# A change to a kernel

A Trainium2 kernel in Tile. Each change is traced through the code before it is run; then its result is given, and at the end why.

## The inputs

From the reference program:

~~~python
D_MODEL = 1024
BATCH = 1
SEQ = 1024
DEPTH = 1
DEC_BATCH = 8
DEC_SEQ = 16
PAST_LEN = 512
CHUNK = 64
LEFT_CHUNKS = 8
BAND = LEFT_CHUNKS * CHUNK
N_HEADS = 16
HEAD_DIM = 64
ATTN_WIDTH = N_HEADS * HEAD_DIM
ATTN_SCALE = HEAD_DIM ** -0.5
MAX_REL = 128
LRU_WIDTH = 1024
LRU_BLOCKS = 16
LRU_BLOCK = LRU_WIDTH // LRU_BLOCKS
CONV_W = 4
LRU_C = 8.0
PEER_HEADS = 8
N_KEYS = 128
N_EXPERTS = N_KEYS * N_KEYS
D_KEY = 256
HALF_KEY = D_KEY // 2
TOPK_HALF = 16
TOPK = 16
TOKEN_BLOCK = 128
EPS = 1e-6
NEG_INF = -1e30
IN_COLS = 3 * ATTN_WIDTH + 2 * LRU_WIDTH + 2 * D_MODEL
SPLITS = (ATTN_WIDTH, 2 * ATTN_WIDTH, 3 * ATTN_WIDTH, 3 * ATTN_WIDTH + LRU_WIDTH,
          3 * ATTN_WIDTH + 2 * LRU_WIDTH, 3 * ATTN_WIDTH + 2 * LRU_WIDTH + D_MODEL)
kernel_name = 'hybrid_stream_band_rglru_peer'
~~~

The reference program's inputs, by name, type and shape:

~~~text
x_prompt: float32 [1, 1024, 1024]
x_sample: float32 [8, 16, 1024]
cache_k: float32 [1, 8, 512, 16, 64]
cache_v: float32 [1, 8, 512, 16, 64]
state_conv: float32 [1, 8, 3, 1024]
state_lru: float32 [1, 8, 1024]
norm_mix: float32 [1, 1024]
w_in: float32 [1, 1024, 7168]
rel_table: float32 [1, 16, 257]
conv_w: float32 [1, 4, 1024]
conv_b: float32 [1, 1024]
lru_wr: float32 [1, 16, 64, 64]
lru_br: float32 [1, 1024]
lru_wi: float32 [1, 16, 64, 64]
lru_bi: float32 [1, 1024]
lru_lambda: float32 [1, 1024]
w_branch_attn: float32 [1, 1024, 1024]
w_branch_lru: float32 [1, 1024, 1024]
w_out: float32 [1, 1024, 1024]
norm_ffn: float32 [1, 1024]
peer_wq: float32 [1, 1024, 2048]
peer_keys1: float32 [1, 8, 128, 128]
peer_keys2: float32 [1, 8, 128, 128]
peer_u: float32 [1, 16384, 1024]
peer_v: float32 [1, 16384, 1024]
norm_final: float32 [1024]
~~~

## The kernel

This version passes the check below. Parts that the changes do not touch are left out, as marked.

~~~python
from collections import deque
from contextlib import ExitStack
import numpy as np
import concourse.bass as bass
import concourse.tile as tile
from concourse import mybir
from concourse._compat import with_exitstack
F32 = mybir.dt.float32
U32 = mybir.dt.uint32
I32 = mybir.dt.int32
U16 = mybir.dt.uint16
F32R = mybir.dt.float32r
F16 = mybir.dt.float16
BF16 = mybir.dt.bfloat16
ACTF = mybir.ActivationFunctionType
ALU = mybir.AluOpType
AX = mybir.AxisListType
D = 1024
KT = 8
NPB = 8
SB = 8
NB = 9
TT = NB * 128
NH = 16
EPS = 1e-6
NEG = -1e30
LOW = -3e38
GELU_A = 0.044715
# ... lines 29 to 41 stand in the diff
@with_exitstack
def kernel_body(ctx, tc, a):
    nc = tc.nc
# ... lines 45 to 51 stand in the diff
    sm_p = ctx.enter_context(tc.tile_pool(name="sm", bufs=4))
    dr_p = ctx.enter_context(tc.tile_pool(name="dr", bufs=1, space=bass.MemoryType.DRAM))
    ps_p = ctx.enter_context(tc.tile_pool(name="ps_p", bufs=2, space=bass.MemoryType.PSUM))
# ... lines 55 to 63 stand in the diff
    nc.sync.dma_start(far_s, a["far_s"])
    iota = const.tile([128, 128], F16, name="iota")
    P.iota(iota, pattern=[[1, 128]], base=0, channel_multiplier=0, allow_small_or_imprecise_dtypes=True)
    xr_last = const.tile([128, 8, 3], F32, name="xr_last")
    h_last = const.tile([128, 8], F32, name="h_last")
    V.memset(xr_last, 0.0)
    V.memset(h_last, 0.0)
    st_conv = const.tile([128, 8, 8, 3], F32, name="st_conv")
    nc.sync.dma_start(st_conv, a["st_conv"])
    st_lru = const.tile([128, 8, 8], F32, name="st_lru")
    nc.sync.dma_start(st_lru, a["st_lru"])
    conv_s = const.tile([128, 8, 8, 3], F32, name="conv_s")
    lru_s = const.tile([128, 8, 8], F32, name="lru_s")
    hb = const.tile([128, 2, 8], F32, name="hb")
    V.tensor_scalar(hb, par[:, B_R:B_I + 1, :], 0.5, None, op0=ALU.mult)
    sp = const.tile([128, 8], F32, name="sp")
    t0 = const.tile([128, 8], F32, name="sp0")
    t1 = const.tile([128, 8], F32, name="sp1")
    t2 = const.tile([128, 8], F32, name="sp2")
    lam = par[:, LAM, :]
    V.tensor_scalar(t0, lam, -1.0, None, op0=ALU.mult)
    V.tensor_tensor(t1, lam, t0, op=ALU.min)
    S.activation(t1, t1, ACTF.Exp)
    V.tensor_scalar(t2, t1, 2.0, None, op0=ALU.add)
    V.reciprocal(t2, t2)
    V.tensor_tensor(t1, t1, t2, op=ALU.mult)
    V.tensor_tensor(t2, t1, t1, op=ALU.mult)
    V.memset(sp, 1.0 / 17.0)
    for n in (15, 13, 11, 9, 7, 5, 3, 1):
        V.tensor_tensor(sp, sp, t2, op=ALU.mult)
        V.tensor_scalar(sp, sp, 1.0 / n, None, op0=ALU.add)
    V.scalar_tensor_tensor(sp, t1, 2.0, sp, op0=ALU.mult, op1=ALU.mult)
    V.scalar_tensor_tensor(sp, t0, 0.0, sp, op0=ALU.max, op1=ALU.add)
    sp4 = const.tile([128, 8], F32, name="sp4")
    V.tensor_scalar(sp4, sp, 4.0, None, op0=ALU.mult)
    sp4n = const.tile([128, 8], F32, name="sp4n")
    V.tensor_scalar(sp4n, sp, -4.0, None, op0=ALU.mult)
    xt_d = {b: dr_p.tile([128, D], F32, name=f"xt_d{b}") for b in range(NB)}
    s_d = {b: dr_p.tile([8, 128, 2, 128], F32, name=f"s_d{b}") for b in range(NB)}
    e_d = {b: dr_p.tile([128, 128], I32, name=f"e_d{b}") for b in GATHER}
# ... lines 104 to 113 stand in the diff
        V.tensor_tensor(q, r, r, op=ALU.mult)
        V.tensor_tensor(q, q, m, op=ALU.mult)
        V.tensor_scalar(q, q, -0.5, 1.5, op0=ALU.mult, op1=ALU.add)
        V.tensor_tensor(r, r, q, op=ALU.mult)
        return r
    def ssq(x, junk, q_=""):
        ss = sm_p.tile([128, 1], F32, name="ss" + q_)
        S.activation(junk, x, ACTF.Square, accum_out=ss)
        return ss
    def split(hi, lo, src, eng):
# ... lines 124 to 129 stand in the diff
        if hi is None:
# ... lines 131 to 137 stand in the diff
        T.matmul(out, r32(lh), r32(rh), start=first, stop=False)
        T.matmul(out, r32(lh), r32(rl), start=False, stop=False)
        T.matmul(out, r32(ll), r32(rh), start=False, stop=last)
    def proj(src, x, Tn):
        hi, lo = load_split(src)
        ps = ps_p.tile([128, Tn], F32, name="pp", tag="pp")
        for k in range(KT):
            mm3(ps, (hi[:, k, :], lo[:, k, :]), (x[:, 0, k, 0:Tn], x[:, 1, k, 0:Tn]), k == 0, k == KT - 1)
        return ps
    def transpose_in(x, dst, c0):
        pt = ps_s.tile([128, 8, 128], F32, name="tr", tag="S")
        for k in range(8):
            T.transpose(pt[:, k, :], x[:, k * 128:(k + 1) * 128], ident)
        split(dst[:, 0, :, c0:c0 + 128], dst[:, 1, :, c0:c0 + 128], pt, V)
    fill = deque()
    def tick(n=1):
# ... lines 154 to 160 stand in the diff
        Tp = len(pb) * 128
        samp = SB in blocks
        due = [0.0]
        def scr(shape, name, dt=F32):
            return mp["s"].tile(shape, dt, name=name, tag="s")
        def pair(name):
            return mp["big"].tile([128, 2, KT, Tn], F32, name=name, tag="big")
        def pj(src, x):
            ps = proj(src, x, Tn)
            due[0] += rate
            while due[0] >= 1.0:
                due[0] -= 1.0
                tick()
            return ps
        xn = pair("xn")
        gain = w_p.tile([128, D], F32, name="gain", tag="raw", bufs=RAW_BUFS)
        nc.sync.dma_start(gain, a["norm_mix"].to_broadcast([128, D]))
        for i, b in enumerate(blocks):
            x = w_p.tile([128, D], F32, name="x", tag="hi")
            nc.sync.dma_start(x, a["x"][b])
            xs = w_p.tile([128, D], F32, name="xs", tag="lo")
            r = rstd_of(ssq(x, xs))
            V.scalar_tensor_tensor(xs, x, r, gain, op0=ALU.mult, op1=ALU.mult)
            transpose_in(xs, xn, i * 128)
        ol = pair("ol")
        def lru_in(c):
            ps = pj(a["w_in"][CX + c], xn)
            bd = mp["b"].tile([128, 2, 128], F32, name="bd")
            nc.sync.dma_start(bd, a["lru_bd"][c])
            xr = scr([128, 3 + Tn], "xr")
            xc = scr([128, Tn], "xc")
            V.tensor_copy(xr[:, 0:3], xr_last[:, c, :])
            S.copy(xr[:, 3:3 + Tp], ps[:, 0:Tp])
            if samp:
                xq = sm_p.tile([128, 8, 19], F32, name="xq", bufs=1)
                V.tensor_copy(xq[:, :, 0:3], st_conv[:, c])
                S.copy(xq[:, :, 3:19], ps[:, Tp:Tn].rearrange("p (s t) -> p s t", s=8))
            V.tensor_copy(xr_last[:, c, :], xr[:, Tp:Tp + 3])
            V.tensor_scalar(xc[:, 0:Tp], xr[:, 0:Tp], par[:, CW0, c:c + 1], par[:, C_B, c:c + 1],
                            op0=ALU.mult, op1=ALU.add)
            for i in range(1, 4):
                V.scalar_tensor_tensor(xc[:, 0:Tp], xr[:, i:i + Tp], par[:, CW0 + i, c:c + 1], xc[:, 0:Tp],
                                       op0=ALU.mult, op1=ALU.add)
            if samp:
                V.tensor_copy(conv_s[:, c], xq[:, :, 16:19])
                xcs = xc[:, Tp:Tn].rearrange("p (s t) -> p s t", s=8)
                V.tensor_scalar(xcs, xq[:, :, 0:16], par[:, CW0, c:c + 1], par[:, C_B, c:c + 1],
                                op0=ALU.mult, op1=ALU.add)
                for i in range(1, 4):
                    V.scalar_tensor_tensor(xcs, xq[:, :, i:i + 16], par[:, CW0 + i, c:c + 1], xcs,
                                           op0=ALU.mult, op1=ALU.add)
            return bd, xc
# ... lines 213 to 223 left out
        def lru_gates(c, bd, xc, gb):
            pr = ps_p.tile([128, Tn], F32, name="pp", tag="pp")
            T.matmul(pr, bd[:, 0, :], xc, start=True, stop=True)
            tr = scr([128, Tn], "tr")
            S.activation(tr, pr, ACTF.Tanh, scale=0.5, bias=hb[:, 0, c:c + 1])
            pi = ps_p.tile([128, Tn], F32, name="pp", tag="pp")
            T.matmul(pi, bd[:, 1, :], xc, start=True, stop=True)
            ti = scr([128, Tn], "ti")
            S.activation(ti, pi, ACTF.Tanh, scale=0.5, bias=hb[:, 1, c:c + 1])
            av = scr([128, Tn], "av")
            S.activation(av, tr, ACTF.Exp, scale=sp4n[:, c:c + 1], bias=sp4n[:, c:c + 1])
            S.activation(tr, tr, ACTF.Tanh, scale=sp4[:, c:c + 1], bias=sp4[:, c:c + 1])
            V.scalar_tensor_tensor(xc, ti, 1.0, xc, op0=ALU.add, op1=ALU.mult)
            S.activation(ti, av, ACTF.Square)
            V.scalar_tensor_tensor(tr, ti, 1.0, tr, op0=ALU.add, op1=ALU.mult)
            S.activation(tr, tr, ACTF.Sqrt)
            V.scalar_tensor_tensor(xc, xc, 0.5, tr, op0=ALU.mult, op1=ALU.mult)
            h = ti
            V.tensor_tensor_scan(h[:, 0:Tp], av[:, 0:Tp], xc[:, 0:Tp], h_last[:, c:c + 1],
                                 op0=ALU.mult, op1=ALU.add)
            V.tensor_copy(h_last[:, c:c + 1], h[:, Tp - 1:Tp])
            if samp:
                bs = xc[:, Tp:Tn].rearrange("p (s t) -> p s t", s=8)[:, :, 0:1]
                as_ = av[:, Tp:Tn].rearrange("p (s t) -> p s t", s=8)[:, :, 0:1]
                ah = sm_p.tile([128, 8, 1], F32, name="ah")
                V.tensor_tensor(ah, as_, st_lru[:, c].unsqueeze(2), op=ALU.mult)
                V.tensor_tensor(bs, bs, ah, op=ALU.add)
                V.memset(as_, 0.0)
                V.tensor_tensor_scan(h[:, Tp:Tn], av[:, Tp:Tn], xc[:, Tp:Tn], 0.0,
                                     op0=ALU.mult, op1=ALU.add)
                V.tensor_copy(lru_s[:, c].unsqueeze(2),
# ... lines 255 to 263 stand in the diff
            tg = scr([128, Tn], "tg")
            S.activation(tg, pg, ACTF.Tanh, scale=0.5)
            return tg
        tgs = deque([gate(CGR), gate(CGR + 1)])
        for c in range(KT):
            tg = tgs.popleft()
            pm = pj(a["w_bl"][c], ol)
            V.scalar_tensor_tensor(tg, tg, 1.0, pm, op0=ALU.add, op1=ALU.mult)
            nc.sync.dma_start(mr_d[c], tg)
            if c + 2 < KT:
                tgs.append(gate(CGR + c + 2))
        oa = pair("oa")
        w0 = max(0, blocks[0] - 4)
        nprev = blocks[0] - w0
        q_d = dr_p.tile([8, 128, 128], F32, name="q_d") if samp else None
        def softmax(s, n, bias, near):
# ... lines 280 to 283 left out
            V.tensor_tensor(sn, sn, bias, op=ALU.add)
            mx = sm_p.tile([128, 1], F32, name="mx")
            V.tensor_reduce(out=mx, in_=sv, axis=AX.XY if n > 512 else AX.X, op=ALU.max, negate=True)
            p = scr([128, n], "p")
            sm = sm_p.tile([128, 1], F32, name="sum")
            S.activation(p.rearrange("p (a c) -> p a c", a=2) if n > 512 else p, sv, ACTF.Exp, bias=mx,
                         accum_out=sm)
            V.reciprocal(sm, sm)
            S.activation(p, p, ACTF.Copy, scale=sm)
            return p
        def turn(s, p, n):
            pT = scr([128, n // 128, 128], "pT")
            nk = n // 128
            for m in range(2 if nk > 4 else 1):
                n0, n1 = 4 * m, min(4 * m + 4, nk)
# ... lines 299 to 302 left out
        def qkv(hp, st):
            c0 = nprev * 128
            def q_():
# ... lines 306 to 310 left out
                st["b"] = bias = mp["b"].tile([128, 2, 256], F32, name="bias")
# ... lines 312 to 322 left out
            def k_():
                st["k"] = kT = mp["kv"].tile([128, nprev + nb, 128], F32, name="kT")
# ... lines 325 to 330 left out
            def v_():
                st["v"] = vv = mp["kv"].tile([128, nprev + nb, 128], F32, name="vv")
# ... lines 333 to 338 left out
                pt = ps_p.tile([128, 4, 128], F32, name="tr", tag="pp")
# ... lines 340 to 345 left out
        def prompt_unit(hp, st, i, b, e):
# ... lines 347 to 353 left out
                s = ps_s.tile([128, 2, 512], F32, name="S", tag="S")
# ... lines 355 to 362 left out
            def second(pT):
                if e == 0:
                    po_of[hp, i] = ps_p.tile([128, 128], F32, name="pp", tag="pp")
                po = po_of[hp, i]
# ... lines 367 to 373 left out
        held = {}
        def sample_unit(hg, sq):
            def load():
                if sq == 0:
                    held["k"] = mp["b"].tile([128, 4, 128], F32, name="kns", tag="kns", bufs=1)
                    nc.sync.dma_start(held["k"], a["k_all"][SB, hg * 4:hg * 4 + 4].rearrange("h c t -> c h t"))
                    held["v"] = mp["b"].tile([128, 4, 128], F32, name="vns", tag="vns", bufs=1)
                    nc.sync.dma_start(held["v"], a["v_all"][SB, :, hg * 4:hg * 4 + 4, :])
                    held["q"] = mp["b"].tile([128, 4, 128], F32, name="qs", tag="qs", bufs=1)
                    nc.sync.dma_start(held["q"], q_d[hg * 4:hg * 4 + 4].rearrange("h c t -> c h t"))
                    held["b"] = mp["b"].tile([128, 128], F32, name="bs1", tag="bs1", bufs=1)
# ... lines 385 to 397 left out
                s = ps_s.tile([128, 2, 512], F32, name="S", tag="S")
# ... lines 399 to 406 left out
            vns = {}
            def second(pT):
                po = ps_p.tile([128, 128], F32, name="pp", tag="pp")
# ... lines 410 to 418 left out
                pt = ps_p.tile([128, 4, 2, 16], F32, name="tr", tag="pp")
# ... lines 420 to 426 left out
        late = deque()
# ... lines 428 to 442 left out
        st = {}
        for f in qkv(0, st):
            f()
        for hp in range(8):
            units = [prompt_unit(hp, st, i, b, e) for i, b in enumerate(pb) for e in range(2)]
            if samp and hp >= 4:
                units += [sample_unit(0, 2 * (hp - 4)), sample_unit(0, 2 * (hp - 4) + 1)]
            st = {}
            more = deque(qkv(hp + 1, st) if hp < 7 else [gate_a(c) for c in range(2 if samp else KT)])
            n = len(more)
            for i, u in enumerate(units):
                k = (n * (i + 1)) // len(units) - (n * i) // len(units)
                step(u, [more.popleft() for _ in range(k)])
        if samp:
            for sq in range(8):
                step(sample_unit(1, sq), [gate_a(sq)] if sq >= 2 else ())
        while late:
            step(None)
        mg = pair("mg")
        for c in range(KT):
            tg = scr([128, Tn], "tg")
            nc.sync.dma_start(tg, tg_d[c])
            mr = scr([128, Tn], "mr")
            nc.sync.dma_start(mr, mr_d[c])
            pm = pj(a["w_ba"][c], oa)
# ... lines 468 to 493 stand in the diff
            qs = []
            for hf in range(2):
                pq = pj(a["wq"][2 * h + hf], xt2)
                q = scr([128, Tn], "pq")
                S.copy(q, pq)
                qs.append(q)
# ... lines 500 to 515 stand in the diff
        def head(h):
            def go():
                if h == 0:
                    st["v"] = tk.tile([128, 2, 8, 16], F32, name="val")
                    st["i"] = tk.tile([128, 2, 8, 16], U16, name="idx")
                sc = tk.tile([128, 2, 128], F32, name="sc", bufs=2)
                nc.sync.dma_start(sc, s_d[b][h])
                for hf in range(2):
                    v, ix = st["v"][:, hf], st["i"][:, hf]
                    V.max(v[:, h, 0:8], sc[:, hf, :])
                    V.max_index(ix[:, h, 0:8], v[:, h, 0:8], sc[:, hf, :])
                    V.match_replace(sc[:, hf, :], v[:, h, 0:8], sc[:, hf, :], LOW)
                    V.max(v[:, h, 8:16], sc[:, hf, :])
                    V.max_index(ix[:, h, 8:16], v[:, h, 8:16], sc[:, hf, :])
            return go
        def candidates():
            v1, v2 = st["v"][:, 0], st["v"][:, 1]
            st["c"] = cand = tk.tile([128, 8, 64], F32, name="cand")
            for dst, a0, na, nbb in ((0, 0, 1, 16), (16, 1, 3, 8), (40, 4, 4, 4), (56, 8, 8, 1)):
                V.tensor_tensor(
                    cand[:, :, dst:dst + na * nbb].rearrange("p h (a b) -> p h a b", a=na),
                    v1[:, :, a0:a0 + na].unsqueeze(3).to_broadcast([128, 8, na, nbb]),
                    v2[:, :, 0:nbb].unsqueeze(2).to_broadcast([128, 8, na, nbb]), op=ALU.add)
            st["ts"] = tk.tile([128, 8, 16], F32, name="ts")
            st["tp"] = tk.tile([128, 8, 16], U32, name="tp")
        def pick(h0):
            def go():
                ts, tp, cand = st["ts"], st["tp"], st["c"]
                for h in range(h0, h0 + 4):
                    V.max(ts[:, h, 0:8], cand[:, h, :])
                    V.max_index(tp[:, h, 0:8], ts[:, h, 0:8], cand[:, h, :])
                    V.match_replace(cand[:, h, :], ts[:, h, 0:8], cand[:, h, :], LOW)
                    V.max(ts[:, h, 8:16], cand[:, h, :])
                    V.max_index(tp[:, h, 8:16], ts[:, h, 8:16], cand[:, h, :])
            return go
        def ranks():
            tpf = st["tp"].rearrange("p h k -> p (h k)")
            pf = tk.tile([128, 128], F32, name="pf")
            V.tensor_copy(pf, tpf)
            m1 = tk.tile([128, 128], F32, name="m1")
            m2 = tk.tile([128, 128], F32, name="m2")
            m3 = tk.tile([128, 128], F32, name="m3")
            V.tensor_scalar(m1, pf, 16.0, None, op0=ALU.is_ge)
# ... lines 559 to 565 stand in the diff
                V.tensor_scalar(tf, m1, float(c1), float(c0), op0=ALU.mult, op1=ALU.add)
                V.scalar_tensor_tensor(tf, m2, float(c2), tf, op0=ALU.mult, op1=ALU.add)
                V.scalar_tensor_tensor(out, m3, float(c3), tf, op0=ALU.mult, op1=ALU.add)
            comb(sh, 15, -8, -4, -3)
            V.tensor_tensor(sh, tpf, sh, op=ALU.bitwise_and)
            V.tensor_copy(rb, sh)
            comb(sh, 4, -1, -1, -2)
            V.tensor_tensor(sh, tpf, sh, op=ALU.logical_shift_right)
            comb(ra, 0, -1, -5, -42)
            V.tensor_tensor(ra, ra, sh, op=ALU.add)
        def lookup(hf):
            def go():
                rk = st["ra"] if hf == 0 else st["rb"]
                xf = tk.tile([128, 8, 16], F32, name=f"xf{hf}", tag=f"m{1 + 2 * hf}")
# ... lines 580 to 586 stand in the diff
                    V.tensor_tensor(oh, oh, xf[:, 4 * q:4 * q + 4].unsqueeze(2).to_broadcast([128, 4, 16, 16]),
                                    op=ALU.mult)
                    V.tensor_reduce(out=res[:, 4 * q:4 * q + 4, :], in_=oh, axis=AX.X, op=ALU.add)
            return go
        def weights():
            ts = st["ts"]
            ii = [st["e", hf].rearrange("p h k -> p (h k)") for hf in range(2)]
            g = tk.tile([128, 8, 16], F32, name="gd", tag="pf")
            V.tensor_tensor(g, ts, ts[:, :, 0:1].to_broadcast([128, 8, 16]), op=ALU.subtract)
            S.activation(g, g, ACTF.Exp)
            sm = tk.tile([128, 8], F32, name="gs")
            V.tensor_reduce(out=sm, in_=g, axis=AX.X, op=ALU.add)
            V.reciprocal(sm, sm)
# ... lines 600 to 661 stand in the diff
        n0 = 4 * DENSE.index(b)
        st = {}
        def part(c, t4):
            def go():
                if c == 0 and t4 == 0:
                    st["t"] = gp["st"].tile([128, 4, 128], F32, name="tab")
                    nc.sync.dma_start(st["t"], tab_d[b])
# ... lines 669 to 690 stand in the diff
        xt2 = dp["x"].tile([128, 2, KT, Td], F32, name="xd")
        accs = []
        for i, b in enumerate(DENSE):
            x = w_p.tile([128, D], F32, name="xt", tag="lo")
            nc.sync.dma_start(x, xt_d[b])
            transpose_in(x, xt2, i * 128)
            acc = dp["x"].tile([128, D], F32, name=f"acc{i}")
            nc.sync.dma_start(acc, x2_d[b])
            accs.append(acc)
        def u_phase(e, gt):
            tick(2)
            ps = ps_p.tile([128, Td], F32, name="pp", tag="pp")
            hi, lo = load_split(a["peer_ut"][e])
            for k in range(KT):
                mm3(ps, (hi[:, k, :], lo[:, k, :]), (xt2[:, 0, k, :], xt2[:, 1, k, :]), k == 0, k == KT - 1)
            wh = dp["w"].tile([128, Td], F32, name="wh")
            wl = dp["w"].tile([128, Td], F32, name="wl")
            w = dp["w"].tile([128, Td], F32, name="wf", bufs=1)
            S.activation(w, ps, ACTF.Gelu_apprx_tanh)
            w3 = w.rearrange("p (c t) -> p c t", t=32)
            V.tensor_tensor(w3, w3, gt[:, :, e % ECH, :], op=ALU.mult)
            split(wh, wl, w, V)
            return wh, wl
        def load_v(e):
            vh = dp["v"].tile([128, D], F32, name="vh")
            vl = dp["v"].tile([128, D], F32, name="vl")
            return load_split(a["peer_v"][e], vh, vl, (128, D))
        def load_g(c):
# ... lines 719 to 734 stand in the diff
        for c in range(nch):
            for e in range(c * ECH + 1, (c + 1) * ECH):
                ws.append(u_phase(e, gt))
                vs.append(load_v(e))
            nxt = []
# ... lines 740 to 746 stand in the diff
            out = w_p.tile([128, D], F32, name="yo", tag="hi")
            finish(b, accs[i], out)
# ... lines 749 to 774 stand in the diff
    nc.sync.dma_start(a["lru_s"], lru_s)
def layout(inp):
    f = np.float32
    inp = {k: np.asarray(v) for k, v in inp.items()}
    def wt(w):
        n = w.shape[1] // 128
        return np.ascontiguousarray(w.reshape(8, 128, n, 128).transpose(2, 1, 0, 3))
    def pc(v):
# ... lines 783 to 793 stand in the diff
    i = np.arange(128)[:, None]
    j = np.arange(256)[None, :]
    bias = tab[:, np.clip(i + 128 - j, -128, 128) + 128]
    bias[:, 0:64, 192:256] = NEG
    d["bias_p"] = np.ascontiguousarray(bias)
    rows = np.arange(128)
    hl, qi = rows // 16, rows % 16
    heads = np.stack([hg * 8 + hl for hg in range(2)])
    d["far_s"] = np.ascontiguousarray(tab[heads, 256].T)
    kpos = 384 + np.arange(128)
    ix = np.clip(512 + qi[:, None] - kpos[None, :], -128, 128) + 128
    d["bias_s1"] = np.ascontiguousarray(tab[heads[:, :, None], ix[None]])
    b2 = np.full((2, 8, 128, 128), NEG, f)
    ix2 = qi[:, None] - np.arange(16)[None, :] + 128
    new = tab[heads[:, :, None], ix2[None]]
# ... lines 809 to 811 left out
    d["norm_ffn"] = inp["norm_ffn"].reshape(1, D)
    d["norm_final"] = inp["norm_final"].reshape(1, D)
    sc = inp["state_conv"][0]
    d["st_conv"] = np.ascontiguousarray(sc.reshape(8, 3, 8, 128).transpose(3, 2, 0, 1))
    d["st_lru"] = np.ascontiguousarray(inp["state_lru"][0].reshape(8, 8, 128).transpose(2, 1, 0))
    d["w_in"] = wt(inp["w_in"][0])
    d["w_ba"] = wt(inp["w_branch_attn"][0])
    d["w_bl"] = wt(inp["w_branch_lru"][0])
    d["w_o"] = wt(inp["w_out"][0])
    d["wq"] = wt(inp["peer_wq"][0])
    bd = np.zeros((8, 128, 2, 128), f)
    for n, w in enumerate((inp["lru_wr"][0], inp["lru_wi"][0])):
        for c in range(8):
            for e in range(2):
                bd[c, 64 * e:64 * e + 64, n, 64 * e:64 * e + 64] = w[2 * c + e]
    d["lru_bd"] = bd
    d["keysT"] = np.ascontiguousarray(
        np.stack([inp["peer_keys1"][0], inp["peer_keys2"][0]], axis=1).transpose(0, 3, 1, 2))
    ck = inp["cache_k"][0]
# ... lines 831 to 837 stand in the diff
_OUTS = {
    "y": (NB, 128, D), "k_all": (NB, 8, 128, 128), "v_all": (NB, 128, 8, 128),
    "conv_p": (128, 8, 3), "lru_p": (128, 8), "conv_s": (128, 8, 8, 3), "lru_s": (128, 8, 8),
}
def kernel(**inputs):
    import concourse.bacc as bacc
    from concourse.bass_utils import run_bass_kernel_spmd
    arrays = layout(inputs)
    nc = bacc.Bacc("TRN2", target_bir_lowering=False, num_devices=1)
    aps = {k: nc.dram_tensor(k, v.shape, mybir.dt.from_np(v.dtype), kind="ExternalInput").ap()
# ... lines 848 to 853 left out
    y = np.asarray(o["y"])
    k = np.asarray(o["k_all"]).transpose(0, 3, 1, 2).reshape(TT, D)
    v = np.asarray(o["v_all"]).reshape(TT, D)
    c = np.ascontiguousarray
    def rows(m, lo, hi, shape):
        return c(m[lo:hi]).reshape(shape)
    return (
        c(y[:8]).reshape(1, 1024, D), c(y[8]).reshape(8, 16, D),
        rows(k, 512, 1024, (1, 1, 512, 16, 64)), rows(v, 512, 1024, (1, 1, 512, 16, 64)),
        c(np.asarray(o["conv_p"]).transpose(2, 1, 0)).reshape(1, 1, 3, D),
        c(np.asarray(o["lru_p"]).T).reshape(1, 1, D),
# ... lines 865 to 868 left out
~~~

## The check

Each version is built for the chip and then run in the instruction-level simulator with its race detector on. The run must end, and the outputs must be finite and agree with the reference within bounds. A version can fail by a data race, a semaphore race, a deadlock, NaN or inf, wrong values, a read of memory that it has not written, or a refusal by the build. The simulator fills memory that was never written with NaN and refuses most reads of bytes that still belong to an earlier tile. Tile gives a tile its slot at its first write; tiles of one tag take their slots in the order in which the code first writes them, while other ready work may be reordered; a deadlock over slots is found when the kernel is built.

## Change 1, to the kernel above

~~~diff
--- before.py
+++ after.py
@@ -29,13 +29,13 @@
 GELU_C = 0.7978845608028654
 CQ, CK, CV, CX, CG, CGA, CGR = (8 * i for i in range(7))
 GROUPS = ((0, 1), (2, 3, 4, SB), (5, 6, 7))
-DENSE = (2, 3, 4, SB)
-GATHER = (0, 1, 5, 6, 7)
-UV_BUFS = 4
-RAW_BUFS = 3
-S_BUFS = (10, 8, 9)
+DENSE = (3, 4, SB, 7)
+GATHER = (0, 1, 2, 5, 6)
+ROW_BUFS = 6
+RAW_BUFS = 4
+S_BUFS = (10, 8, 8)
 RATE = (0, 0.4, 1.9)
-LO_DVE = 3
+LO_DVE = (1, 3, 3, 3)
 ECH = 4
 def r32(ap):
     return ap.bitcast(F32R)
@@ -45,7 +45,7 @@
     V, S, P, T = nc.vector, nc.scalar, nc.gpsimd, nc.tensor
     const = ctx.enter_context(tc.tile_pool(name="const", bufs=1))
     w_p = ctx.enter_context(tc.tile_pool(name="w", bufs=2))
-    g_p = ctx.enter_context(tc.tile_pool(name="g", bufs=UV_BUFS))
+    g_p = ctx.enter_context(tc.tile_pool(name="g", bufs=ROW_BUFS))
     res_p = ctx.enter_context(tc.tile_pool(name="res", bufs=1))
     sel_p = ctx.enter_context(tc.tile_pool(name="sel", bufs=1))
     tk = ctx.enter_context(tc.tile_pool(name="tk", bufs=1))
@@ -55,9 +55,9 @@
     ps_s = ctx.enter_context(tc.tile_pool(name="ps_s", bufs=3, space=bass.MemoryType.PSUM))
     ident = const.tile([128, 128], F32, name="ident")
     nc.sync.dma_start(ident, a["ident"])
-    par = const.tile([128, 8, 8], F32, name="par")
+    par = const.tile([128, 9, 8], F32, name="par")
     nc.sync.dma_start(par, a["par"])
-    (CW0, CW1, CW2, CW3, C_B, B_R, B_I, LAM) = range(8)
+    (CW0, CW1, CW2, CW3, C_B, B_R, B_I, LAM, GAIN) = range(9)
     far = const.tile([128, 16], F32, name="far")
     nc.sync.dma_start(far, a["far_p"])
     far_s = const.tile([128, 2], F32, name="far_s")
@@ -104,10 +104,11 @@
     g_d = {b: dr_p.tile([128, 128], F32, name=f"g_d{b}") for b in GATHER}
     tab_d = {b: dr_p.tile([128, 4, 128], F32, name=f"tab_d{b}") for b in DENSE}
     x2_d = {b: dr_p.tile([128, D], F32, name=f"x2_d{b}") for b in range(NB)}
-    def rstd_of(ss, q_=""):
+    def rstd_of(ss, q_="", r=None):
         m = sm_p.tile([128, 1], F32, name="rs_m" + q_)
         V.tensor_scalar(m, ss, 1.0 / D, EPS, op0=ALU.mult, op1=ALU.add)
-        r = sm_p.tile([128, 1], F32, name="rs_r" + q_)
+        if r is None:
+            r = sm_p.tile([128, 1], F32, name="rs_r" + q_)
         S.activation(r, m, ACTF.Sqrt)
         V.reciprocal(r, r)
         q = sm_p.tile([128, 1], F32, name="rs_q" + q_)
@@ -124,6 +125,7 @@
         S.copy(r32(hi), src)
         eng.tensor_tensor(r32(lo), src, hi, op=ALU.subtract)
     nw = [0]
+    phase = [0]
     def load_split(src, hi=None, lo=None, shape=(128, KT, 128)):
         raw = w_p.tile(list(shape), F32, name="raw", tag="raw", bufs=RAW_BUFS)
         nc.sync.dma_start(raw, src)
@@ -131,7 +133,7 @@
             hi = w_p.tile(list(shape), F32, name="hi", tag="hi")
             lo = w_p.tile(list(shape), F32, name="lo", tag="lo")
         nw[0] += 1
-        split(hi, lo, raw, V if nw[0] % LO_DVE == 0 else P)
+        split(hi, lo, raw, V if nw[0] % LO_DVE[phase[0]] == 0 else P)
         return hi, lo
     def mm3(out, l, r, first, last):
         (lh, ll), (rh, rl) = l, r
@@ -154,7 +156,7 @@
         for _ in range(n):
             if fill:
                 fill.popleft()()
-    def mixer(mp, blocks, rate):
+    def mixer(mp, blocks, t0, rate, after):
         nb = len(blocks)
         Tn = nb * 128
         pb = [b for b in blocks if b < NPB]
@@ -255,9 +257,11 @@
                               h[:, Tp:Tn].rearrange("p (s t) -> p s t", s=8)[:, :, 15:16])
             V.scalar_tensor_tensor(h, h, 0.5, gb, op0=ALU.mult, op1=ALU.mult)
             split(ol[:, 0, c, :], ol[:, 1, c, :], h, V)
+        st = lru_in(0)
         for c in range(KT):
-            st = lru_in(c)
+            nxt = lru_in(c + 1) if c + 1 < KT else None
             lru_gates(c, *st, lru_gelu(c))
+            st = nxt
         mr_d = dr_p.tile([KT, 128, Tn], F32, name=f"mr_d{blocks[0]}")
         def gate(col):
             pg = pj(a["w_in"][col], xn)
@@ -468,26 +472,41 @@
             V.scalar_tensor_tensor(tg, tg, 1.0, pm, op0=ALU.add, op1=ALU.mult)
             P.tensor_tensor(tg, mr, tg, op=ALU.add)
             split(mg[:, 0, c, :], mg[:, 1, c, :], tg, V)
-        yT = pair("yT")
+        xt2 = pair("xt2")
+        x2T = []
         for c in range(KT):
             pm = pj(a["w_o"][c], mg)
-            S.activation(yT[:, 0, c, :], pm, ACTF.Copy, scale=0.5)
-        xt2 = pair("xt2")
-        gain = w_p.tile([128, D], F32, name="gain", tag="raw", bufs=RAW_BUFS)
-        nc.sync.dma_start(gain, a["norm_ffn"].to_broadcast([128, D]))
-        for i, b in enumerate(blocks):
-            x2 = w_p.tile([128, D], F32, name="x2", tag="hi")
-            nc.sync.dma_start(x2, a["x"][b])
+            x2c = (mp["c"].tile([128, Tn], F32, name="x2c", tag="c") if c < 4 else
+                   mp["kv"].tile([128, Tn], F32, name="x2c", tag=("kT", "vv")[c % 2]))
+            x2T.append(x2c)
+            xT = scr([128, Tn], "xT")
+            nc.sync.dma_start(xT, a["xT"][c, :, t0:t0 + Tn])
+            V.scalar_tensor_tensor(x2c, pm, 0.5, xT, op0=ALU.mult, op1=ALU.add)
+            gc = par[:, GAIN, c:c + 1]
+            S.activation(r32(xt2[:, 0, c, :]), x2c, ACTF.Copy, scale=gc)
+            V.scalar_tensor_tensor(r32(xt2[:, 1, c, :]), x2c, gc, xt2[:, 0, c, :], op0=ALU.mult, op1=ALU.subtract)
+        rs = []
+        def tokens(i):
+            b = blocks[i]
             pt = ps_s.tile([128, 8, 128], F32, name="tr", tag="S")
             for k in range(8):
-                T.transpose(pt[:, k, :], yT[:, 0, k, i * 128:(i + 1) * 128], ident)
-            V.tensor_tensor(x2, x2, pt.rearrange("p a b -> p (a b)"), op=ALU.add)
-            nc.sync.dma_start(x2_d[b], x2)
-            xt = w_p.tile([128, D], F32, name="xt", tag="lo")
-            r = rstd_of(ssq(x2, xt))
-            V.scalar_tensor_tensor(xt, x2, r, gain, op0=ALU.mult, op1=ALU.mult)
-            nc.sync.dma_start(xt_d[b], xt)
-            transpose_in(xt, xt2, i * 128)
+                T.transpose(pt[:, k, :], x2T[k][:, i * 128:(i + 1) * 128], ident)
+            hs = []
+            ss = sm_p.tile([128, 2], F32, name="ss2")
+            for m in range(2):
+                x2 = scr([128, 512], "x2")
+                S.copy(x2, pt[:, 4 * m:4 * m + 4, :].rearrange("p k t -> p (k t)"))
+                nc.scalar.dma_start(x2_d[b][:, m * 512:m * 512 + 512], x2)
+                sq = scr([128, 512], "sq")
+                S.activation(sq, x2, ACTF.Square, accum_out=ss[:, m:m + 1])
+                hs.append((x2, sq))
+            V.tensor_tensor(ss[:, 0:1], ss[:, 0:1], ss[:, 1:2], op=ALU.add)
+            r = mp["b"].tile([128, 1], F32, name=f"r{i}", bufs=1)
+            rstd_of(ss[:, 0:1], "", r)
+            rs.append(r)
+            for m, (x2, xt) in enumerate(hs):
+                V.scalar_tensor_tensor(xt, x2, r, gain[:, m * 512:m * 512 + 512], op0=ALU.mult, op1=ALU.mult)
+                nc.scalar.dma_start(xt_d[b][:, m * 512:m * 512 + 512], xt)
         def wq(h):
             keys = mp["b"].tile([128, 2, 128], F32, name="keys", tag="bd")
             nc.sync.dma_start(keys, a["keysT"][h])
@@ -500,16 +519,23 @@
             return keys, qs
         def scores(h, keys, qs):
             for i, b in enumerate(blocks):
+                if i % 2 == 0:
+                    so = mp["b"].tile([128, 2, 2, 128], F32, name="so", tag=("kns", "vns")[i // 2], bufs=1)
                 sc = ps_p.tile([128, 2, 128], F32, name="pp", tag="pp")
                 for hf in range(2):
                     T.matmul(sc[:, hf, :], qs[hf][:, i * 128:(i + 1) * 128], keys[:, hf, :], start=True, stop=True)
-                so = scr([128, 2, 128], "so")
-                S.copy(so, sc)
-                nc.sync.dma_start(s_d[b][h], so)
+                S.activation(so[:, i % 2], sc, ACTF.Copy, scale=rs[i])
+                nc.scalar.dma_start(s_d[b][h], so[:, i % 2])
+        gain = w_p.tile([128, D], F32, name="gain", tag="raw", bufs=RAW_BUFS)
+        nc.sync.dma_start(gain, a["norm_ffn"].to_broadcast([128, D]))
         prev = wq(0)
+        for i in range(nb):
+            tokens(i)
         for h in range(8):
             nxt = wq(h + 1) if h < 7 else None
             scores(h, *prev)
+            if h in after:
+                after[h]()
             prev = nxt
     def select(b):
         st = {}
@@ -559,7 +585,7 @@
             V.tensor_scalar(m2, pf, 40.0, None, op0=ALU.is_ge)
             V.tensor_scalar(m3, pf, 56.0, None, op0=ALU.is_ge)
             st["ra"] = ra = tk.tile([128, 128], F32, name="ra")
-            st["rb"] = rb = tk.tile([128, 128], F32, name="rb")
+            st["rb"] = rb = tk.tile([128, 128], F32, name="rb", tag="pf")
             sh = tk.tile([128, 128], U32, name="sh")
             tf = tk.tile([128, 128], F32, name="tf")
             def comb(out, c0, c1, c2, c3):
@@ -580,7 +606,7 @@
                 V.tensor_copy(xf, st["i"][:, hf])
                 st["e", hf] = res = tk.tile([128, 8, 16], F32, name=f"i{hf}", tag=("m2", "tf")[hf])
                 for q in range(2):
-                    oh = tk.tile([128, 4, 16, 16], BF16, name="oh")
+                    oh = tk.tile([128, 4, 16, 16], BF16, name="oh", tag="cand")
                     V.tensor_tensor(oh.rearrange("p h k r -> p (h k) r"),
                                     rk[:, 64 * q:64 * q + 64].unsqueeze(2).to_broadcast([128, 64, 16]),
                                     iota[:, 0:16].unsqueeze(1).to_broadcast([128, 64, 16]), op=ALU.is_equal)
@@ -600,62 +626,69 @@
             V.tensor_tensor(g, g, sm.unsqueeze(2).to_broadcast([128, 8, 16]), op=ALU.mult)
             gf = g.rearrange("p h k -> p (h k)")
             if b in DENSE:
-                pt = ps_p.tile([128, 4, 128], F32, name="tr", tag="pp")
-                for n, src in enumerate((ii[0], ii[1], gf)):
-                    T.transpose(pt[:, n, :], src, ident)
-                tab = tk.tile([128, 4, 128], F32, name="tab")
-                S.copy(tab[:, 0:2, :], pt[:, 0:2, :])
-                gh = tk.tile([128, 128], F16, name="gh")
-                S.activation(gh, pt[:, 2, :], ACTF.Copy, scale=16384.0)
-                V.tensor_copy(tab[:, 2, :], gh)
-                V.scalar_tensor_tensor(tab[:, 3, :], pt[:, 2, :], 16384.0, tab[:, 2, :],
-                                       op0=ALU.mult, op1=ALU.subtract)
-                nc.sync.dma_start(tab_d[b], tab)
+                fill.insert(0 if b == DENSE[3] else min(3, len(fill)), lambda: tables(ii, gf))
             else:
                 ei = tk.tile([128, 128], I32, name="ei", tag="ra")
                 V.scalar_tensor_tensor(ei, ii[0], 128.0, ii[1], op0=ALU.mult, op1=ALU.add)
                 nc.sync.dma_start(e_d[b], ei)
                 nc.sync.dma_start(g_d[b], gf)
+        def tables(ii, gf):
+            pt = ps_p.tile([128, 4, 128], F32, name="tr", tag="pp")
+            for n, src in enumerate((ii[0], ii[1], gf)):
+                T.transpose(pt[:, n, :], src, ident)
+            tab = tk.tile([128, 4, 128], F32, name="tab", tag="cand")
+            S.copy(tab[:, 0:2, :], pt[:, 0:2, :])
+            gh = tk.tile([128, 128], F16, name="gh")
+            S.activation(gh, pt[:, 2, :], ACTF.Copy, scale=16384.0)
+            V.tensor_copy(tab[:, 2, :], gh)
+            V.scalar_tensor_tensor(tab[:, 3, :], pt[:, 2, :], 16384.0, tab[:, 2, :],
+                                   op0=ALU.mult, op1=ALU.subtract)
+            rc = tk.tile([128, 128], F32, name="rc", tag="m1")
+            V.tensor_scalar(rc, tab[:, 2, :], 1e-30, None, op0=ALU.max)
+            V.reciprocal(rc, rc)
+            V.tensor_tensor(tab[:, 3, :], tab[:, 3, :], rc, op=ALU.mult)
+            nc.sync.dma_start(tab_d[b], tab)
         return ([head(h) for h in range(8)] + [candidates, pick(0), pick(4), ranks, lookup(0), lookup(1), weights])
     def finish(b, x2, tmp, q_=""):
         r = rstd_of(ssq(x2, tmp, q_), q_)
         nc.sync.dma_start(tmp, a["norm_final"].to_broadcast([128, D]))
         V.scalar_tensor_tensor(x2, x2, r, tmp, op0=ALU.mult, op1=ALU.mult)
         nc.sync.dma_start(a["y"][b], x2)
-    def gather(b, fused_gelu):
-        NBAT = 2
+    def gather_rows(table, ei, j):
+        t = g_p.tile([128, D], F32, name="row", tag="g")
+        P.indirect_dma_start(out=t, out_offset=None, in_=table,
+                             in_offset=bass.IndirectOffsetOnAxis(ap=ei[:, j:j + 1], axis=0))
+        return t
+    def gather(b):
         ei = sel_p.tile([128, 128], I32, name="ei")
         nc.sync.dma_start(ei, e_d[b])
+        hh = sel_p.tile([128, 128], F32, name="hh")
+        xt = res_p.tile([128, D], F32, name="xt")
+        nc.sync.dma_start(xt, xt_d[b])
+        for j in range(128):
+            u = gather_rows(a["peer_u"], ei, j)
+            V.scalar_tensor_tensor(u, u, 1.0, xt, op0=ALU.mult, op1=ALU.mult, accum_out=hh[:, j:j + 1])
         g = sel_p.tile([128, 128], F32, name="gw")
         nc.sync.dma_start(g, g_d[b])
-        xt = res_p.tile([128, D], F32, name="xt")
-        nc.sync.dma_start(xt, xt_d[b])
         x2 = res_p.tile([128, D], F32, name="x2")
         nc.sync.dma_start(x2, x2_d[b])
-        for j0 in range(0, 128, NBAT):
-            tiles = []
-            hh = sm_p.tile([128, NBAT], F32, name="hh")
-            for j in range(NBAT):
-                uv = g_p.tile([128, 2 * D], F32, name="uv", tag="g")
-                P.indirect_dma_start(out=uv, out_offset=None, in_=a["uv"],
-                                     in_offset=bass.IndirectOffsetOnAxis(ap=ei[:, j0 + j:j0 + j + 1], axis=0))
-                V.scalar_tensor_tensor(uv[:, 0:D], uv[:, 0:D], 1.0, xt, op0=ALU.mult, op1=ALU.mult,
-                                       accum_out=hh[:, j:j + 1])
-                tiles.append(uv)
-            q = sm_p.tile([128, NBAT], F32, name="gq")
-            if fused_gelu:
-                S.activation(q, hh, ACTF.Gelu_apprx_tanh)
-                V.tensor_tensor(q, q, g[:, j0:j0 + NBAT], op=ALU.mult)
-            else:
-                V.tensor_tensor(q, hh, hh, op=ALU.mult)
-                V.tensor_scalar(q, q, GELU_A, 1.0, op0=ALU.mult, op1=ALU.add)
-                V.tensor_tensor(q, q, hh, op=ALU.mult)
-                S.activation(q, q, ACTF.Tanh, scale=GELU_C)
-                V.scalar_tensor_tensor(q, q, 1.0, hh, op0=ALU.add, op1=ALU.mult)
-                V.scalar_tensor_tensor(q, q, 0.5, g[:, j0:j0 + NBAT], op0=ALU.mult, op1=ALU.mult)
-            for j in range(NBAT):
-                V.scalar_tensor_tensor(x2, tiles[j][:, D:2 * D], q[:, j:j + 1], x2, op0=ALU.mult, op1=ALU.add)
-        finish(b, x2, xt, "g")
+        q = sel_p.tile([128, 128], F32, name="q")
+        if b in GROUPS[2]:
+            S.activation(q, hh, ACTF.Gelu_apprx_tanh)
+            V.tensor_tensor(q, q, g, op=ALU.mult)
+        else:
+            V.tensor_tensor(q, hh, hh, op=ALU.mult)
+            V.tensor_scalar(q, q, GELU_A, 1.0, op0=ALU.mult, op1=ALU.add)
+            V.tensor_tensor(q, q, hh, op=ALU.mult)
+            S.activation(q, q, ACTF.Tanh, scale=GELU_C)
+            V.scalar_tensor_tensor(q, q, 1.0, hh, op0=ALU.add, op1=ALU.mult)
+            V.scalar_tensor_tensor(q, q, 0.5, g, op0=ALU.mult, op1=ALU.mult)
+        for j in range(128):
+            v = gather_rows(peer_v, ei, j)
+            V.scalar_tensor_tensor(x2, v, q[:, j:j + 1], x2, op0=ALU.mult, op1=ALU.add)
+        tmp = g_p.tile([128, D], F32, name="yf", tag="g")
+        finish(b, x2, tmp, "g")
+    peer_v = a["peer_v"].rearrange("e p d -> (e p) d")
     NCH = 4 * len(DENSE)
     G_d = dr_p.tile([NCH, 128, 128, 32], F32, name="G_d")
     def build_g(gp, b):
@@ -669,22 +702,28 @@
                 if t4 == 0:
                     st["s"] = gp["st"].tile([128, 128, 32], F32, name="st")
                 tab, sg = st["t"], st["s"]
-                pg = ps_p.tile([128, 4, 128], F32, name="pg", tag="pp")
+                oh = gp["oh"].tile([128, 4, 3, 128], F16, name="oh1")
                 for j in range(4):
                     t = c * 32 + t4 * 4 + j
-                    oh = gp["oh"].tile([128, 3, 128], F16, name="oh1")
-                    P.tensor_scalar(oh[:, 0, :], iota, tab[:, 1, t:t + 1], None, op0=ALU.is_equal)
-                    for n in range(2):
-                        V.tensor_scalar(oh[:, 1 + n, :], iota, tab[:, 0, t:t + 1], tab[:, 2 + n, t:t + 1],
-                                        op0=ALU.is_equal, op1=ALU.mult)
-                    for n in range(2):
-                        T.matmul(pg[:, j, :], oh[:, 0, :], oh[:, 1 + n, :], start=(n == 0), stop=(n == 1))
-                S.activation(sg[:, :, t4 * 4:t4 * 4 + 4].rearrange("p i t -> p t i"), pg, ACTF.Copy,
-                             scale=2.0 ** -14)
-                if t4 == 7:
-                    nc.sync.dma_start(G_d[n0 + c], sg)
+                    P.tensor_scalar(oh[:, j, 0, :], iota, tab[:, 1, t:t + 1], None, op0=ALU.is_equal)
+                    V.tensor_scalar(oh[:, j, 1, :], iota, tab[:, 0, t:t + 1], tab[:, 2, t:t + 1],
+                                    op0=ALU.is_equal, op1=ALU.mult)
+                    S.activation(oh[:, j, 2, :], oh[:, j, 1, :], ACTF.Copy, scale=tab[:, 3, t:t + 1])
+                later.append(lambda: products(c, t4, oh, sg))
+                if len(later) > 1:
+                    later.popleft()()
             return go
-        return [part(c, t4) for c in range(4) for t4 in range(8)]
+        def products(c, t4, oh, sg):
+            pg = ps_p.tile([128, 4, 128], F32, name="pg", tag="pp")
+            for j in range(4):
+                for n in range(2):
+                    T.matmul(pg[:, j, :], oh[:, j, 0, :], oh[:, j, 1 + n, :], start=(n == 0), stop=(n == 1))
+            S.activation(sg[:, :, t4 * 4:t4 * 4 + 4].rearrange("p i t -> p t i"), pg, ACTF.Copy,
+                         scale=2.0 ** -14)
+            if t4 == 7:
+                nc.sync.dma_start(G_d[n0 + c], sg)
+        later = deque()
+        return [part(c, t4) for c in range(4) for t4 in range(8)] + [lambda: later.popleft()()]
     def dense(dp):
         nd = len(DENSE)
         Td = nd * 128
@@ -719,16 +758,20 @@
             gt = dp["g"].tile([128, NCH, ECH, 32], F32, name="gt")
             nc.sync.dma_start(gt, G_d[:, :, c * ECH:(c + 1) * ECH, :].rearrange("n p i t -> p n i t"))
             return gt
-        def v_phase(ws, vs):
-            for i in range(nd):
-                po = ps_s.tile([128, 2, 512], F32, name="S", tag="S")
+        kept = [ps_s.tile([128, 2, 512], F32, name="S", tag="S") for _ in range(2)]
+        def v_phase(c, ws, vs):
+            for i in (2, 0, 3, 1):
+                held = i < len(kept)
+                po = kept[i] if held else ps_s.tile([128, 2, 512], F32, name="S", tag="S")
                 c1 = slice(i * 128, i * 128 + 128)
                 for n, ((wh, wl), (vh, vl)) in enumerate(zip(ws, vs)):
                     for q, (l, r) in enumerate(((wh, vh), (wh, vl), (wl, vh))):
                         for m in range(2):
                             T.matmul(po[:, m, :], r32(l[:, c1]), r32(r[:, m * 512:m * 512 + 512]),
-                                     start=(n == 0 and q == 0), stop=(n == ECH - 1 and q == 2))
-                V.tensor_tensor(accs[i], accs[i], po.rearrange("p m c -> p (m c)"), op=ALU.add)
+                                     start=(n == 0 and q == 0 and (c == 0 or not held)),
+                                     stop=(n == ECH - 1 and q == 2 and (c == nch - 1 or not held)))
+                if not held or c == nch - 1:
+                    V.tensor_tensor(accs[i], accs[i], po.rearrange("p m c -> p (m c)"), op=ALU.add)
         nch = 128 // ECH
         gt = load_g(0)
         ws, vs = [u_phase(0, gt)], [load_v(0)]
@@ -740,7 +783,7 @@
             if c + 1 < nch:
                 gt = load_g(c + 1)
                 nxt = [u_phase((c + 1) * ECH, gt)]
-            v_phase(ws, vs)
+            v_phase(c, ws, vs)
             ws = nxt
             vs = [load_v((c + 1) * ECH)] if nxt else []
         for i, b in enumerate(DENSE):
@@ -749,26 +792,33 @@
     es_g = ExitStack()
     gp = {}
     for n, blocks in enumerate(GROUPS):
+        phase[0] = n
         if n == 2:
             gp["st"] = es_g.enter_context(tc.tile_pool(name="st", bufs=1, side="right", reuse_waits="tile"))
-            gp["oh"] = es_g.enter_context(tc.tile_pool(name="oh", bufs=4, side="right", reuse_waits="tile"))
-            for b in DENSE:
+            gp["oh"] = es_g.enter_context(tc.tile_pool(name="oh", bufs=2, side="right", reuse_waits="tile"))
+            for b in DENSE[0:3]:
                 fill.extend(build_g(gp, b))
         with ExitStack() as es:
             mp = {}
-            for nm, bufs in (("big", 2), ("s", S_BUFS[n]), ("kv", 2), ("b", 2)) + ((("c", 3),) if SB in blocks else ()):
+            for nm, bufs in (("big", 2), ("s", S_BUFS[n]), ("kv", 2), ("b", 2), ("c", 5 if SB in blocks else 4)):
                 mp[nm] = es.enter_context(tc.tile_pool(name=f"{nm}{n}", bufs=bufs, reuse_waits="tile"))
-            mixer(mp, blocks, RATE[n])
-        tick(len(fill))
+            late = select(DENSE[3]) if n == 2 else []
+            mixer(mp, blocks, sum(len(g) for g in GROUPS[:n]) * 128, RATE[n], dict(enumerate(late[:8])))
+        if late:
+            fill.extendleft(late[:7:-1])
+            fill.extend(build_g(gp, DENSE[3]))
+        tick(10 ** 6)
         for b in blocks:
-            fill.extend(select(b))
+            if b != DENSE[3]:
+                fill.extend(select(b))
     es_g.close()
     with ExitStack() as es:
         dp = {nm: es.enter_context(tc.tile_pool(name=f"d{nm}", bufs=bufs, reuse_waits="tile"))
               for nm, bufs in (("x", 1), ("w", ECH + 1), ("v", ECH), ("g", 2))}
+        phase[0] = 3
         dense(dp)
     for b in GATHER:
-        gather(b, b not in GROUPS[0])
+        gather(b)
     nc.sync.dma_start(a["conv_p"], xr_last)
     nc.sync.dma_start(a["lru_p"], h_last)
     nc.sync.dma_start(a["conv_s"], conv_s)
@@ -783,11 +833,14 @@
         return v.reshape(8, 128).T
     d = {}
     d["x"] = np.concatenate([inp["x_prompt"].reshape(8, 128, D), inp["x_sample"].reshape(1, 128, D)])
+    order = [b for g in GROUPS for b in g]
+    d["xT"] = np.ascontiguousarray(d["x"][order].reshape(TT, 8, 128).transpose(1, 2, 0))
     d["ident"] = np.eye(128, dtype=f)
     cw = inp["conv_w"][0]
     d["par"] = np.ascontiguousarray(np.stack(
         [pc(cw[i]) for i in range(4)]
-        + [pc(inp["conv_b"][0]), pc(inp["lru_br"][0]), pc(inp["lru_bi"][0]), pc(inp["lru_lambda"][0])], axis=1))
+        + [pc(inp["conv_b"][0]), pc(inp["lru_br"][0]), pc(inp["lru_bi"][0]), pc(inp["lru_lambda"][0]),
+           pc(inp["norm_ffn"].reshape(D))], axis=1))
     d["norm_mix"] = inp["norm_mix"].reshape(1, D)
     tab = inp["rel_table"][0]
     d["far_p"] = np.ascontiguousarray(np.broadcast_to(tab[:, 256], (128, 16)))
@@ -831,7 +884,7 @@
     d["cache_k"] = np.ascontiguousarray(ck.reshape(8, 512, 8, 128).transpose(0, 2, 3, 1))
     d["cache_v"] = np.ascontiguousarray(
         inp["cache_v"][0].reshape(8, 4, 128, 8, 128).transpose(0, 3, 2, 1, 4))
-    d["uv"] = np.concatenate([inp["peer_u"][0], inp["peer_v"][0]], axis=1)
+    d["peer_u"] = inp["peer_u"][0]
     d["peer_ut"] = np.ascontiguousarray(inp["peer_u"][0].reshape(128, 128, 8, 128).transpose(0, 3, 2, 1))
     d["peer_v"] = inp["peer_v"][0].reshape(128, 128, D)
     return d
~~~

### Trace

1. Hunks in order.
- Constants: DENSE=(3,4,SB,7), GATHER=(0,1,2,5,6), ROW_BUFS, RAW_BUFS 4, S_BUFS, LO_DVE tuple.
- Pool "g" bufs 6; `par` nine rows; `rstd_of` takes `r`; `split` engine chosen by `phase`; mixer signature.
- `lru_in` runs one column ahead.
- Norm/transposition rebuilt: `x2T`, `tokens`, scores scaled by `rs`; tags c, kT, vv, kns, vns.
- `select`: tags pf and cand shared; `tables` deferred through `fill`.
- `gather` in two passes of 128 rows.
- `build_g`: batched `oh1`, delayed `products`.
- `v_phase`: two PSUM tiles kept over all chunks.
- Driver: `late` heads, pool c everywhere, `phase`.
- Layout: `xT`, ninth `par` row, `peer_u` replaces `uv`.

2. `par`. Host stacks 4+4+1=9 vectors through `pc`, and the tile is [128,9,8]; GAIN=8 is in range. `lam = par[:, LAM, :]` is still index 7.

3. LO_DVE. phase 0..2 in groups, 3 in dense. In phase 0, `nw % 1 == 0` always, so V splits. No index passes 3.

4. `lru_in(c+1)` before `lru_gates(c)`. Does state cross columns? `xr_last[:, c]`, `h_last[:, c]` and `conv_s[:, c]` are per column. Tag bd has two buffers: bd(c) and bd(c+1) live, and bd(c+2) is written only after gates(c). `xq` (bufs=1) is consumed inside `lru_in`. Tag s: xc(c), xr/xc(c+1), tr, ti, av, plus the gelu's tiles, against 8 slots; xr frees after its own taps. The gelu's lines are left out; the visible count is 5 long-lived tiles.

5. Tag big, bufs 2: xn, ol, oa, mg, xt2. oa takes ol's slot, mg takes xn's, and xt2 takes oa's. The first write of xt2 is in the w_o loop, after every `pj(a["w_ba"][c], oa)`, so oa has no later reader. mg lives beside it: two slots, two tiles.

6. x2T, eight tiles live until `tokens`. c=0..3 take tag c (bufs 4 or 5); c=4,6 take kT and c=5,7 take vv, two buffers each. Attention readers end before `while late` finishes, so these slots are free. Size: Tn ≤ nprev·128+Tn holds for kv.

7. Is `xT` in the right order? Host order is concatenated GROUPS; t0 is 0, 256, 768, giving 256+512+384=1152=TT columns. `d["x"][order].reshape(TT,8,128).transpose(1,2,0)` gives [8,128,TT]. Reads `[c, :, t0:t0+Tn]` match.

8. Arithmetic: x2 = 0.5·pm + xT, hi = round(x2·gain), lo = x2·gain − hi. r is omitted from xt2 and applied as `scale=rs[i]`; sc's partitions are tokens because qs is the stationary operand, so [128,1] is right. `so` halves are written before each DMA; i//2 ≤ 1 for nb=4. In group 1, kns and vns belong to finished sample units.

9. `tokens`: pt is two banks in ps_s; `x2`/`sq` take 4 scr slots while wq(0)'s two q tiles stay: 6 of 8. `gain` is assigned before `tokens` runs, and the closure reads the new one; raw holds gain plus two wq loads, of four. `rs` is filled for all i before `scores`. For m=0,1 accum columns 0 and 1 are both written, then added.

10. Tags in `select`. pf: pf is read by m1..m3, then rb is first written in ranks, and gd in weights after lookup(1) read rb. cand: cand, four oh, tab. Tables for block 3 is inserted at index 3, behind head(0..2) of block 4, before its `candidates` and `ranks`; heads touch only val, idx, sc. So m2, tf, pf are read before being recycled. For SB, fill continues with build_g(3), and index 3 lands ahead of build_g(SB). rc shares m1 with xf0, finished in lookup(0).

11. Late block 7. `after[h]` runs after `scores(h)`, so `s_d[7][h]` is written first. Are val/idx still owned by SB's select? The group-1 fill is 60 items plus 3 tables; about 80 projections at 1.9 give about 152 ticks before wq, so those are long done. `extendleft(late[:7:-1])` puts late[8..14] in order on the left; weights then inserts tables at 0, ahead of build_g(7). `tick(10 ** 6)` drains everything.

12. `build_g`. Part k writes oh k, then runs products k−1. Part k+1 needs a slot: two buffers, and k−1's readers are already written. First trip: later length 1, nothing popped. At (1,0), products(0,7) ends sg and its DMA; the new sg is first written at (1,1). After part 31 one product remains, popped by the trailing lambda. Table 3 is lo/max(hi,1e-30); with hi=0, oh row 1 is 0, product 0, finite. With hi ≠ 0, row 2 is lo rounded to fp16.

13. PSUM `kept`. ps_s has 3 slots of two banks. c=0 first writes: i=2, kept0, i=3, kept1. kept1 takes the slot released by i=2's add. From c=1 only i=2 and i=3 turn over the one remaining slot; the language allocates from a free pool, so a kept slot need not come round. Other ps_s users in dense: `transpose_in` precedes; ticks there run select(5) and select(6), the gather branch, with no transposes.

14. Accumulation flags: kept tiles use start only at c=0,n=0,q=0 and add once at the end. The Trainium skill says a first matmul clears bits over its whole bank × quadrants; does another group open there? Each m is a separate 2 KiB bank, and live tiles never share one. Unheld tiles keep start per chunk and add per chunk.

15. Gather. `peer_v` rearranged to 16384 rows and `peer_u` are offset-0 tables; ei, hh, q, g are sel tiles. All 128 hh columns are written by `accum_out` before the GELU. Row slots free after each V op. tmp comes from tag g; `finish` writes it as junk, then as gain. GATHER ∪ DENSE covers all nine blocks; all xt_d, x2_d, e_d, g_d are written before, select(5,6) being drained by 256 ticks in dense against 30 items.

16. Space, group 2, bytes. Base: const about 3600, w 32768, g 24576, res 8192, sel 2048, tk about 10528, sm 2144: 83856. Group: big 49152, s 8×2560=20480, kv 14336, bd/bias/so 10240, c 6144, st 16384, tab 2048, oh 6144: 124928. Sum 208784 against 224−16 KiB, about 208 KiB. Left-out tiles might add to this; the same sum for the earlier code is about 205840. Group 1: big 65536, s 20480, kv 12288, b 16000, c 10240 = 124544, lower. The printed lines fit by about 4 KB, assuming the hidden tiles use the visible tags.

17. PSUM pp: `pj` ticks while ps is unread; a tick needs one pp slot for pg or pt and frees it within `products` or `tables`, so two buffers suffice there. Units holding `po` between e=0 and e=1 meet the same demand for one pg per tick; the ordering in `step` is left out.

18. Engines: GpSimd gets only SBUF operands in `oh[:, j, 0, :]` and splits; PSUM reads are on V and S; no V instruction takes two PSUM tensors (`pm` with `xT`, `pt` with `tab`). ACT DMAs are plain HWDGE.

19. Weighing. No step ended in a fault. The riskiest new access is the kept PSUM pair, closed by the write order `for i in (2, 0, 3, 1)` with one free slot left and `start=... (c == 0 or not held)`. What remains uncertain is space in group 2 and the slot order in hidden lines. The forecast is a pass.

Verdict before the run: it passes the check (chance of passing: 80 in 100).

### Result

The version passed the check.

## Why change 1 passed

A near version produced NaN or inf:

~~~text
NonfiniteError: tab_d7_171 has 65536 nan elements, 100%
~~~

From that version to this one:

~~~diff
--- before.py
+++ after.py
@@ -627,5 +627,5 @@
             gf = g.rearrange("p h k -> p (h k)")
             if b in DENSE:
-                fill.insert(min(3, len(fill)), lambda: tables(ii, gf))
+                fill.insert(0 if b == DENSE[3] else min(3, len(fill)), lambda: tables(ii, gf))
             else:
                 ei = tk.tile([128, 128], I32, name="ei", tag="ra")
~~~

The riskiest place is the table of block 7, `DENSE[3]`. Its selection ends while its own `build_g` is already queued: the driver runs `fill.extendleft(late[:7:-1])` and then `fill.extend(build_g(gp, DENSE[3]))`. When `weights` is popped and nothing older remains, the head of `fill` is `part(0, 0)`, which reads `tab_d[b]` with `nc.sync.dma_start(st["t"], tab_d[b])`. Only `tables` writes that DRAM tile.

The passing line inserts `tables` at index 0, so its store is written before that load. Tile derives the dependency from the order of the code, so a load written first has no writer to wait for.

The near version used `min(3, len(fill))`. With the older work drained, three parts of block 7 came before `tables`. The message fits exactly: `tab_d7_171` has 65536 NaN elements, and 128·4·128 = 65536, the whole tile unwritten.

The other three dense blocks may keep index 3. Behind 3 and 4 stand the heads of the next block, which do not touch `m2`, `tf`, `pf` or `cand`; behind SB stand parts of block 3, whose table is already written. `tick(10 ** 6)` also drains the entries that are inserted while draining. The rule comes from the code and the message.

The trace in hindsight. The forecast was right. Step 11 decided it: "weights then inserts tables at 0, ahead of build_g(7)" names the line that the near run shows to be needed, though not the unwritten read of `tab_d` that it prevents.

The space total of step 16 adds up to 208784 bytes against about 208 KiB. It and step 17 rested partly on left-out lines, as did the gelu's slots in step 4. The pass settles these for the build and the simulator: the pools fit, the `kept` PSUM pair causes no slot deadlock, and no pp demand blocks. It settles nothing about the chip.

To carry over. When work is inserted at a fixed position of a queue that holds both producers and consumers, list what stands at the head at that moment for each caller, and check that the tile's writer precedes its first reader.
